# A change to a kernel

A Trainium2 kernel in raw Bass. Each change is traced through the code before it is run; then its result is given, and at the end why.

## The inputs

From the reference program:

~~~python
D_MODEL = 1024
BATCH = 1
SEQ = 512
DEPTH = 1
N_HEADS_A = 8
HEAD_DIM = 64
WIDTH_A = N_HEADS_A * HEAD_DIM
KV_RANK = 128
IDX_HEADS = 8
IDX_DIM = 64
TOPK_MAX = 256
N_HEADS_B = 8
WIDTH_B = N_HEADS_B * HEAD_DIM
BLOCK_Q = 128
N_BUCKETS = 32
MAX_EXACT = N_BUCKETS // 2
MAX_DISTANCE = 128
ATTN_SCALE = HEAD_DIM ** -0.5
IDX_SCALE = (IDX_HEADS ** -0.5) * (IDX_DIM ** -0.5)
N_GROUPS = 4
EXPERTS_PER_GROUP = 8
N_EXPERTS = N_GROUPS * EXPERTS_PER_GROUP
D_EXPERT = 256
TOP_K_INNER = 2
PLE_DIM = 256
EPS = 1e-6
_COLS = [
    ("q_a", WIDTH_A),
    ("c_kv", KV_RANK),
    ("q_idx", IDX_HEADS * IDX_DIM),
    ("k_idx", IDX_DIM),
    ("w_idx", IDX_HEADS),
    ("qkv_b", 3 * WIDTH_B),
    ("gate_a", D_MODEL),
    ("gate_b", D_MODEL),
]
IN_COLS = sum(c for _, c in _COLS)
DEPTH_2 = 2
GRID_W = 64
CTX_LEN = 256
N_MIXERS = 3
ROPE_BASE = 10000.0
Q_BLOCK = 128
N_MOD = 6
MLA_HEADS = 8
MLA_NOPE = 128
MLA_ROPE = 64
MLA_V = 128
MLA_Q_RANK = 384
MLA_KV_RANK = 256
def setup_inputs(seed=0):
    out = dict(first_inputs(seed))
    for name, value in second_inputs(seed + 1).items():
        if name != "x":
            out[name + "_2"] = value
    return out
def setup_inputs(seed=0):
    import zlib
    import numpy as np
    out = dict(_drawn_inputs(seed))
    spreads = {}
    factors = {'kv_norm': 2.857,
     'b_r1': 8.0,
     'b_r2': 6.365,
     'ple_norm': 5.958,
     'ctx_2': 3.842,
     'norm1_w_2': 6.856,
     'norm2_w_2': 6.493,
     'mla_q_norm_w_2': 8.0,
     'mla_kv_norm_w_2': 8.0,
     'mla_qn_w_2': 8.0,
     'mla_qr_w_2': 8.0,
     'mla_kn_w_2': 8.0,
     'mla_kr_w_2': 8.0,
     'hg_o_norm_w_2': 8.0}
    for name, (base, spread) in spreads.items():
        noise = np.random.default_rng([zlib.crc32(name.encode()), seed]).standard_normal(out[name].shape)
        drawn = base * np.exp(spread * noise) if base else spread * noise
        out[name] = jnp.asarray(drawn.astype(out[name].dtype))
    for name, factor in factors.items():
        out[name] = (out[name] * factor).astype(out[name].dtype)
    return out
~~~

## The kernel

This version passes the check below. Parts that the changes do not touch are left out, as marked.

~~~python
# ... lines 1 to 4 stand in the diff
F32 = mybir.dt.float32
F32R = mybir.dt.float32r
U32 = mybir.dt.uint32
ALU = mybir.AluOpType
ACT = mybir.ActivationFunctionType
AX = mybir.AxisListType.X
ds = bass.ds
P = 128
D = 1024
KD = D // P
T = 512
C = 256
N = T + C
QT = T // P
EPS = 1e-6
HEADS = 8
# ... lines 21 to 24 left out
N_EXP = 32
# ... lines 26 to 28 left out
PAIR = 2
BANK = 512
# ... lines 31 to 61 left out
def multiply(pe, out, lhs, rhs, start, stop):
    if not isinstance(lhs, Two):
        return pe.matmul(out, lhs, rhs, start=start, stop=stop)
    pe.matmul(out, lhs.high, rhs.high, start=start, stop=False)
    pe.matmul(out, lhs.high, rhs.low, start=False, stop=False)
# ... lines 67 to 73 stand in the diff
        self.eps = self.sb("eps", [P, 1])
        self.vec = self.sb("vectors", [P, VEC_COLS])
        self.mod = self.sb("modulation", [P, 2, 48, 2])
        self.gain = self.sb("gains", [P, 2, 2, KD, 2])
        self.ps = ctx.enter_context(nc.psum_tensor("ps", [P, 8, BANK], F32))
        self.raw = self.sb("weights", [P, PAIR, 2048])
        self.loaded = [[nc.alloc_semaphore(f"loaded{n}{j}") for j in range(PAIR)] for n in range(3)]
        self.psf = self.ps[:, :, :].rearrange("p b n -> p (b n)")
    def sb(self, name, shape, dt=F32):
        return self.ctx.enter_context(self.nc.sbuf_tensor(name, shape, dt))
    def sem(self, name):
        s = self.nc.alloc_semaphore(name)
        self.own.append(s)
        return s
    def two(self, own, name, shape):
        t = own.enter_context(self.nc.sbuf_tensor(name, [P, 2] + shape, F32R))
# ... lines 90 to 96 stand in the diff
        self.own = []
# ... lines 98 to 110 left out
GROUPS = [
# ... lines 112 to 126 left out
def prefetch(K, sp, n, j):
    if n < len(GROUPS):
        w, first, _, words = GROUPS[n][1][0]
# ... lines 130 to 146 left out
        self.groups, self.on_act, self.on_dve, self.after = groups, on_act, on_dve, after
# ... lines 148 to 155 left out
    taken = [K.sem(f"{name}_taken{j}") for j in range(PAIR)]
    lo, single = 0, [0, 0]
    for layer, (source, first, panels, words) in zip(layers, GROUPS[me][1]):
        layer.w, layer.first, layer.words = K.dram[source], first, words
# ... lines 160 to 170 left out
        block = own.enter_context(nc.Block())
# ... lines 172 to 240 left out
    for sem in loaded:
        nc.gpsimd.sem_clear(sem)
def linear(K, name, groups, on_act=None, on_dve=None):
# ... lines 244 to 259 left out
        def _(act):
            for src, dst in pairs:
                act.activation(dst.high, src, ACT.Copy).then_inc(raised, 1)
        @block.vector
        def _(dve):
            for n, (src, dst) in enumerate(pairs):
                if n % 3 < 2:
                    dve.wait_ge(raised, n + 1)
                    dve.tensor_tensor(dst.low, src, dst.high.bitcast(F32), ALU.subtract)
        @block.gpsimd
        def _(pool):
            for n, (src, dst) in enumerate(pairs):
                if n % 3 == 2:
                    pool.wait_ge(raised, n + 1)
                    pool.tensor_tensor(dst.low, src, dst.high.bitcast(F32), ALU.subtract)
# ... lines 275 to 277 left out
        here = K.sem(f"{name}_here")
        @block.sync
        def _(sp):
            for dst, src in pairs:
                sp.dma_start(dst, src).then_inc(here, 16)
            sp.wait_ge(here, 16 * len(pairs))
    K.end()
def rms(K, name, items, gain, shift=None, parts=None):
# ... lines 286 to 294 left out
        upto = [0]
        for item in items:
            upto.append(upto[-1] + len(item[0]))
        block = own.enter_context(nc.Block())
# ... lines 299 to 321 left out
        def _(pe):
            for n, (i, k) in enumerate(steps):
                _, _, c, _, rows = items[i]
                if k == 0 and i >= 4:
                    pe.wait_ge(rooted, i - 3)
                pe.wait_ge(squared, n + 1)
                pe.matmul(K.ps[0:rows, i % 4, 0:c], K.ones[0:rows, 0:rows], sqs[0:rows, n % 2, 0:c],
                          start=k == 0, stop=n + 1 == upto[i + 1]).then_inc(summed, 1)
# ... lines 330 to 349 left out
    R = len(items)
    spans = [(a, min(cols, a + BANK) - a) for a in range(0, cols, BANK)]
    names = ("cleared", "picked", "spread", "squared", "summed", "rooted", "inverted", "raised", "lowered", "back", "scaled")
    S = {n: K.sem(f"{name}_{n}") for n in names}
# ... lines 354 to 361 left out
        block = own.enter_context(nc.Block())
        @block.gpsimd
        def _(pool):
            for n, rows in enumerate(heights):
                pool.memset(pick[rows][:, :], 0.0).then_inc(S["cleared"], 1)
                pool.wait_ge(S["cleared"], n + 1)
                pool.memset(pick[rows][:, R - 1:R], 1.0 / rows).then_inc(S["picked"], 1)
# ... lines 369 to 411 left out
def norm_model(K, own, name, spans, gain, shift=None, room=None):
    h = K.two(own, f"{name}_h", [KD, sum(c for _, c in spans)])
    with ExitStack() as here:
        y = room or here.enter_context(K.nc.sbuf_tensor(f"{name}_y", [P, KD, N], F32))
        items = [([K.x[:, k, a:a + c] for k in range(KD)], [y[:, k, a:a + c] for k in range(KD)], c, D, P)
                 for a, c in spans]
        rms(K, name, items, gain, shift, parts=[[h[:, k, a:a + c] for k in range(KD)] for a, c in spans])
# ... lines 419 to 437 left out
def project_in(K, h, proj, gates, vb, widx):
# ... lines 439 to 442 left out
    def take_w(dve, m, banks, j):
        return dve.tensor_scalar(widx[:, :], banks[0][:, 0:QT * 8], (HEADS ** -0.5) * (HD ** -0.5), None, ALU.mult)
    groups = features_out(h, KD, 256, LAT)
    linears(K, "project", [Layer(groups, on_dve=copy_pair(proj)),
# ... lines 447 to 462 stand in the diff
            sp.dma_start(hot[:, :], d["buckets"]).then_inc(here, 16)
            sp.wait_ge(taken, 2 * HEADS)
            sp.dma_start(d["skew"][:, :, 0:SKEW].rearrange("h p n -> p h n"), rows).then_inc(stored, 16)
            sp.wait_ge(stored, 16)
# ... lines 467 to 489 stand in the diff
def half(h):
    return (h % 2) * HD, (h % 2 + 1) * HD
def select_keys(K, proj, widx, maskadd, cneg):
    nc = K.nc
    scored, positive, summed, chain = (K.sem(f"sel_{n}") for n in ("scored", "positive", "summed", "chain"))
    rel = K.flat[:, 0:2 * T].rearrange("p (b n) -> p b n", b=2)
# ... lines 496 to 502 stand in the diff
                a, b = half(h)
                if n >= 4:
                    pe.wait_ge(positive, n - 3)
                pe.matmul(K.ps[:, n % 4, 0:(i + 1) * P], proj[a:b, QIDX + h // 2, i * P:(i + 1) * P],
                          proj[a:b, KIDX, 0:(i + 1) * P], start=True, stop=True).then_inc(scored, 1)
        @block.scalar
        def _(act):
            for n, (i, h) in enumerate(tasks):
                act.wait_ge(scored, n + 1)
                if n >= 2:
                    act.wait_ge(summed, n - 1)
                act.activation(rel[:, n % 2, 0:(i + 1) * P], K.ps[:, n % 4, 0:(i + 1) * P],
                               ACT.Relu).then_inc(positive, 1)
# ... lines 516 to 542 left out
def attend(K, name, tasks, spare, heads, scale, values, out, bias=False):
    nc = K.nc
    names = ("scored", "masked", "shown", "maxed", "exped", "inverted", "turned", "copied", "valued", "outed", "chain")
    scored, masked, shown, maxed, exped, inverted, turned, copied, valued, outed, chain = (
# ... lines 547 to 560 left out
    with ExitStack() as own:
        small = own.enter_context(nc.sbuf_tensor(f"{name}_small", [P, 4, 4], F32))
        diag = own.enter_context(nc.sbuf_tensor(f"{name}_diag", [P, 2, P], F32))
        block = own.enter_context(nc.Block())
# ... lines 565 to 600 left out
            def _(pool):
                for n, (_, w, _, _, _, b, m) in enumerate(tasks):
                    if n >= 2:
                        pool.wait_ge(shown, n - 1)
                    pool.tensor_tensor(extra[n % 2][:, 0:w], b, m, ALU.add).then_inc(masked, 1)
# ... lines 606 to 653 left out
        def _(act):
            def exp(n):
                w = tasks[n][1]
                act.wait_ge(maxed, n + 1)
                if n >= 2:
                    act.wait_ge(turned, n - 1)
# ... lines 660 to 663 left out
            for n, (h, w, _, k0, q0, _, _) in enumerate(tasks):
                if n + 1 < len(tasks):
                    exp(n + 1)
                act.wait_ge(turned, n + 1)
                if h >= 2:
                    act.wait_ge(valued, h - 1)
                act.activation(turn[h % 2][:, k0:k0 + w // P, q0:q0 + P],
# ... lines 671 to 693 stand in the diff
    with ExitStack() as own:
        maskadd = own.enter_context(nc.sbuf_tensor("maskadd", [P, QT, T], F32))
        c_nat = own.enter_context(nc.sbuf_tensor("c_nat", [P, QT, P], F32))
        w_uk = own.enter_context(nc.sbuf_tensor("w_uk", [P, HEADS // 2, P], F32))
# ... lines 698 to 711 stand in the diff
        for h in range(HEADS):
            for i in range(QT):
                w = (i + 1) * P
                tasks.append((h, w, [(q_abs[:, h, i * P:w], proj[:, CKV, 0:w])], 0, i * P,
                              K.bias[:, h, T - w:T], maskadd[:, i, 0:w]))
# ... lines 717 to 721 left out
def stick_breaking(K, proj, vb, sneg, s01, upper, heads_out):
    nc = K.nc
    names = ("scored", "scaled", "folded", "faded", "softened", "masked", "summed", "logged", "weighed", "valued", "outed")
    scored, scaled, folded, faded, softened, masked, summed, logged, weighed, valued, outed = (
        K.sem(f"stick_{n}") for n in names)
    tasks = [(h, b) for h in range(HEADS) for b in reversed(range(QT))]
# ... lines 728 to 730 left out
    with nc.Block() as block:
        @block.tensor
        def _(pe):
            def scores(n):
                h, b = tasks[n]
                a, e = half(h)
                if n >= 3:
                    pe.wait_ge(scaled, n - 2)
                pe.matmul(K.ps[:, n % 3, b * P:T], proj[a:e, KB + h // 2, b * P:(b + 1) * P],
                          proj[a:e, QB + h // 2, b * P:T], start=True, stop=True).then_inc(scored, 1)
# ... lines 741 to 749 left out
            def value(h):
                a, e = half(h)
                pe.wait_ge(weighed, QT * (h + 1))
                if h >= 2:
                    pe.wait_ge(outed, h - 1)
                for b in range(QT):
# ... lines 756 to 767 stand in the diff
        @block.scalar
        def _(act):
            def soften(n):
                h, b = tasks[n]
                t = tmp[:, n % 4, b * P:T]
                act.wait_ge(scored, n + 1)
                if h >= 2:
                    act.wait_ge(valued, h - 1)
# ... lines 776 to 782 left out
                act.activation(t, t, ACT.Exp, scale=-1.0).then_inc(faded, 1)
                act.wait_ge(faded, n + 1)
                act.activation(t, t, ACT.Ln, bias=1.0).then_inc(softened, 1)
            def weigh(n):
                h, b = tasks[n]
                act.wait_ge(logged, n + 1)
# ... lines 789 to 797 stand in the diff
            steps = [0]
# ... lines 799 to 803 left out
            def plus(n):
# ... lines 805 to 812 left out
            def out(dve, h):
                a, e = half(h)
# ... lines 815 to 827 stand in the diff
    K.end()
def merge(K, heads_out, gates):
    d = K.dram
    with ExitStack() as own:
        merged = own.enter_context(K.nc.sbuf_tensor("merged", [P, KD, T], F32))
        with ExitStack() as here:
# ... lines 834 to 847 left out
def residual_of(K, name, acts, kc, width, spans, gate=None):
# ... lines 849 to 852 left out
def onto_residual(K, acts, kc, width, spans, gate=None, after=False):
# ... lines 854 to 866 left out
TILES = 2 * T // P + N_EXP - 1
# ... lines 868 to 876 left out
        hot, both = sb("hot", P, 2, QT, N_EXP), sb("both", P, QT, N_EXP)
# ... lines 878 to 881 left out
        before = sb("before", P, P)
        place, column = sb("place", P, PAIRS, P), sb("column", P, PAIRS, TILES)
        past, expert = sb("past", 1, TILES, N_EXP), sb("expert", 1, TILES)
        here, logit, chain, shifted, exped = (K.sem(f"route_{n}") for n in (
            "here", "logit", "chain", "shifted", "exped"))
        chosen, ranked, placed, listed = (K.sem(f"route_{n}") for n in ("chosen", "ranked", "placed", "listed"))
        block = own.enter_context(nc.Block())
        @block.sync
        def _(sp):
            for dst, src in ((w[:, :, :], d["w_route"]), (b[:, :], d["b_route"]), (counts[:, :], d["counts"]),
                             (before[:, :], d["masks"][:, 2, :])):
                sp.dma_start(dst, src).then_inc(here, 16)
# ... lines 894 to 912 left out
        def _(act):
            for q in range(QT):
                act.wait_ge(shifted, 2 * q + 1)
                act.activation(gexp[:, :], logits[:, q, 0:4], ACT.Exp, bias=small[:, 0:1],
                               accum_out=small[:, 1:2]).then_inc(exped, 1)
                act.wait_ge(shifted, 2 * q + 2)
                act.activation(small[:, 4:5], small[:, 3:4], ACT.Exp).then_inc(exped, 1)
# ... lines 920 to 1003 left out
    turned, act_took, dve_took, stored = (K.sem(f"rows_{n}") for n in ("turned", "act", "dve", "stored"))
    with ExitStack() as own:
        rows = own.enter_context(nc.sbuf_tensor("h_rows", [P, QT, D], F32))
        block = own.enter_context(nc.Block())
# ... lines 1008 to 1018 left out
        def _(act):
            for q in range(QT):
                act.wait_ge(turned, q + 1)
                act.activation(rows[:, q, 0:BANK], K.ps[:, (q % 2) * 2, :], ACT.Copy).then_inc(act_took, 1)
        @block.vector
        def _(dve):
            for q in range(QT):
                dve.wait_ge(turned, q + 1)
                dve.tensor_copy(rows[:, q, BANK:D], K.ps[:, (q % 2) * 2 + 1, :]).then_inc(dve_took, 1)
        @block.sync
        def _(sp):
            for q in range(QT):
                sp.wait_ge(act_took, q + 1)
                sp.wait_ge(dve_took, q + 1)
                sp.dma_start(d["h_rows"][q * P:(q + 1) * P, :], rows[:, q, :]).then_inc(stored, 16)
            sp.wait_ge(stored, 16 * QT)
# ... lines 1035 to 1054 left out
        index, rows, turned_h = sb("index", 1, dt=U32), sb("rows", D), sb("turned_h", KD, P)
# ... lines 1056 to 1060 left out
        indexed, turned, h_taken, upped, silued, rose, hid_turned, hid_taken, downed, y_act, y_dve, ready = (
            K.sem(f"moe_{n}") for n in ("indexed", "turned", "h_taken", "upped", "silued", "rose", "hid_turned",
                                        "hid_taken", "downed", "y_act", "y_dve", "ready"))
        block = own.enter_context(nc.Block())
# ... lines 1065 to 1185 left out
    weighed, mixed, turned, added = (K.sem(f"mix_{n}") for n in ("weighed", "mixed", "turned", "added"))
    gathered = [nc.alloc_semaphore(f"mix_gathered{n}") for n in range(PAIRS)]
    with ExitStack() as own:
        rows = own.enter_context(nc.sbuf_tensor("mix_rows", [P, PAIRS, D], F32))
        block = own.enter_context(nc.Block())
        @block.gpsimd
        def _(pool):
            for q in range(QT):
                for n in (q, QT + q):
                    pool.indirect_dma_start(rows[:, n, :], None, d["pair_rows"],
                                            bass.IndirectOffsetOnAxis(ap=plan.slot[:, n:n + 1], axis=0)
                                            ).then_inc(gathered[n], 16)
        @block.scalar
        def _(act):
            for q in range(QT):
                act.wait_ge(gathered[q], 16)
                act.activation(rows[:, q, :], rows[:, q, :], ACT.Copy, scale=plan.share[:, q:q + 1]).then_inc(weighed, 1)
# ... lines 1203 to 1301 left out
        rows = own.enter_context(nc.sbuf_tensor("ada_rows", [2, RING, BANK], F32))
        loaded, product, rowed, turned, added = (
            [K.sem(f"ada_{n}{j}") for j in range(RING)] for n in ("loaded", "product", "rowed", "turned", "added"))
# ... lines 1305 to 1307 left out
        block = own.enter_context(nc.Block())
        @block.sync
        def _(sp):
            with sp.Fori(0, panels // RING) as i:
                for j in range(RING):
                    sp.wait_ge(product[j], i + 1)
                    sp.dma_start(slots[:, j, :], d["ada"][i * RING + j]).then_inc(loaded[j], 16)
# ... lines 1315 to 1363 left out
        def _(dve):
            for layer in range(2):
                for n, scale in enumerate((SCALE1, SCALE2)):
                    at = VEC_AT[f"norm{n + 1}_{layer}"][0]
                    dve.scalar_tensor_tensor(out=K.gain[:, layer, n, :, :], in0=K.mod[:, layer, scale:scale + KD, :],
                                             scalar=1.0, op0=ALU.add, op1=ALU.mult,
                                             in1=K.vec[:, at:at + KD].unsqueeze(2).to_broadcast([P, KD, 2]))
def norm_modulated(K, own, layer, n, spans, room=None):
# ... lines 1372 to 1375 left out
def feed_forward(K, layer, spans):
    n = len(spans)
    with ExitStack() as own:
# ... lines 1379 to 1381 left out
        rose = own.enter_context(K.nc.sbuf_tensor(f"ff_rose{layer}", [P, PAIR, N], F32))
# ... lines 1383 to 1404 left out
    made, spun, sined, cosed = (K.sem(f"rope_{n}") for n in ("made", "spun", "sined", "cosed"))
    with ExitStack() as own:
        tmp = own.enter_context(nc.sbuf_tensor("rope_tmp", [64, 2, T], F32))
        block = own.enter_context(nc.Block())
        @block.tensor
        def _(pe):
            for n, t in enumerate(pairs):
                if n >= 4:
                    pe.wait_ge(sined, n - 3)
                pe.matmul(K.ps[0:64, n % 4, :], rot, t, start=True, stop=True).then_inc(made, 1)
        @block.vector
        def _(dve):
            for n, t in enumerate(pairs):
                dve.wait_ge(made, n + 1)
                dve.tensor_tensor(tmp[:, n % 2, :], K.ps[0:64, n % 4, :], sin, ALU.mult).then_inc(sined, 1)
                dve.tensor_tensor(t, t, cos, ALU.mult).then_inc(cosed, 1)
                dve.wait_ge(sined, n + 1)
                dve.wait_ge(cosed, n + 1)
                dve.tensor_tensor(t, t, tmp[:, n % 2, :], ALU.add)
# ... lines 1424 to 1445 left out
    def chunks(which, width, rows=P):
# ... lines 1447 to 1488 left out
    tasks = []
# ... lines 1490 to 1496 left out
        vh = [v[:, t, h * P:(h + 1) * P] for t in range(N // P)]
# ... lines 1498 to 1503 left out
CH = N // P
ORDER = ([4, 5, 0, 1, 2, 3], [5, 4, 3, 2, 1, 0])
LAST = (P - 1, 0)
HG_WORDS = 2 * (3 * N + 2 * T + 9 * P) + 2 * N + LEVELS * T
def recurrence(K, sig, q, inp, lb, masks):
# ... lines 1509 to 1514 left out
    kp = [part(N) for _ in range(2)]
    dec = [part(N) for _ in range(2)]
    key = [part(N) for _ in range(2)]
    qd = [part(T) for _ in range(2)]
    att = [part(T).rearrange("p (c t) -> p c t", c=QT) for _ in range(2)]
    state = [part(4 * P).rearrange("p (c t) -> p c t", c=4) for _ in range(2)]
    knat = [part(5 * P).rearrange("p (c t) -> p c t", c=5) for _ in range(2)]
    vh = part(N).rearrange("p (c t) -> p c t", c=CH)
# ... lines 1523 to 1526 left out
    S = {n: K.sem(f"hg_{n}") for n in names}
# ... lines 1528 to 1539 left out
    with ExitStack() as own:
        elast = own.enter_context(nc.sbuf_tensor("hg_elast", [P, 2, CH], F32))
        block = own.enter_context(nc.Block())
        @block.gpsimd
        def _(pool):
            for n in ("lastdiff", "diffed"):
                pool.sem_inc(S[n], 1)
            with pool.Fori(0, HEADS) as i:
                pool.wait_ge(S["vturned"], i + 1)
                pool.tensor_copy(vt[:, 0:T], inp[:, i, :])
                pool.tensor_copy(vt[:, T:N], K.x[:, i, T:N]).then_inc(S["vstaged"], 1)
# ... lines 1551 to 1560 stand in the diff
                        pool.tensor_tensor(eq, dq, middle(dec[r][:, 0:T], l, r), ALU.subtract)
                        pool.tensor_tensor(ek, middle(dec[r][:, 0:T], l, r), dk, ALU.subtract).then_inc(S["diffed"], 1)
        @block.scalar
        def _(act):
# ... lines 1565 to 1594 stand in the diff
                pe.wait_ge(S["vcopied"], i + 1 + 1)
                pe.wait_ge(S["knat"], i * 2 + r + 1 + 1)
                pe.wait_ge(S["spread"], i * STATES + r * 5 + 1)
                pe.wait_ge(S["outed"], i + 1)
                for n in range(5):
                    mm = pe.matmul(K.psf[:, 6 * BANK + n * P:6 * BANK + (n + 1) * P], knat[r][:, n, :],
# ... lines 1601 to 1604 left out
            with pe.Fori(0, HEADS) as i:
                pe.wait_ge(S["knat"], i * 2 + 1)
# ... lines 1607 to 1610 left out
                mm.then_inc(S["vturned"], 1)
                for r in range(2):
                    p0 = r * (LEVELS + 1)
                    pe.wait_ge(S["key"], i * 2 + r + 1 + 1)
                    pe.wait_ge(S["picked"], i * PRODUCTS + max(p0 - 3, 0) + 1)
                    for c in range(QT):
# ... lines 1617 to 1633 stand in the diff
                        for c in range(QT):
                            g = lev[:, l, c * P:(c + 1) * P]
# ... lines 1636 to 1639 left out
                pe.wait_ge(S["spread"], (i + 1) * STATES + 1)
                pe.wait_ge(S["outed"], i + 1)
                pe.wait_ge(S["qdec"], (i + 1) * 2 + 1)
                for c in range(QT):
                    terms = []
# ... lines 1645 to 1649 left out
                mm.then_inc(S["valued"], 1)
        @block.vector
        def _(dve):
# ... lines 1653 to 1657 left out
            with dve.Fori(0, HEADS) as i:
                for r in range(2):
                    dve.wait_ge(S["ln"], i * 2 + r + 1 + 1)
                    dve.wait_ge(S["diffed"], i * STEPS + 1)
                    dve.wait_ge(S["qexp"], i * 2 + 1)
# ... lines 1663 to 1669 left out
                    dve.wait_ge(S["product"], i * PRODUCTS + 1)
# ... lines 1671 to 1680 stand in the diff
                        qq, _ = sides(q[:, i, :], l, r)
                        _, kk = sides(key[r][:, 0:T], l, r)
                        dve.tensor_tensor(eq, eq, qq, ALU.mult)
                        dve.tensor_tensor(ek, ek, kk, ALU.mult).then_inc(S["grown"], 1)
                    def pick(p):
# ... lines 1686 to 1688 left out
                        mask = masks[:, r, p, :].unsqueeze(1).to_broadcast([P, QT, P])
# ... lines 1690 to 1701 stand in the diff
                        product = K.psf[:, 6 * BANK + n * P:6 * BANK + (n + 1) * P]
                        dve.wait_ge(S["stated"], i * 2 + r + 1 + 1)
                        if n:
                            dve.wait_ge(S["spread"], i * STATES + r * 5 + n + 1)
                            src = state[r][:, max(n - 2, 0), :]
                            dve.scalar_tensor_tensor(out=state[r][:, m, :], in0=src, scalar=elast[:, r, c:c + 1],
                                                     in1=product, op0=ALU.mult, op1=ALU.add).then_inc(S["spread"], 1)
                        else:
                            dve.tensor_copy(state[r][:, 0, :], product).then_inc(S["spread"], 1)
# ... lines 1711 to 1746 left out
        def _(dve):
            dve.tensor_tensor(lb[:, 2, :], K.vec[:, a1:a1 + 2 * HEADS], K.vec[:, a0:a0 + 2 * HEADS],
                              ALU.subtract).then_inc(subbed, 1)
            dve.wait_ge(sided, 2)
            dve.tensor_scalar(lb[:, 2, :], lb[:, 1, :], -1.0, None, ALU.mult)
        @block.scalar
        def _(act):
            act.wait_ge(subbed, 1)
            act.activation(lb[:, 0, :], lb[:, 2, :], ACT.Sigmoid).then_inc(sided, 1)
            act.activation(lb[:, 1, :], lb[:, 2, :], ACT.Sigmoid, scale=-1.0).then_inc(sided, 1)
# ... lines 1757 to 1763 left out
        def _(dve):
            for h in range(HEADS):
                dve.tensor_tensor(q[:, h, :], q[:, h, :], g[:, h, :], ALU.mult)
# ... lines 1767 to 1775 left out
        here = K.sem("start_here")
        @block.sync
        def _(sp):
            for dst, src in ((K.x[:, :, 0:T], d["x"]), (K.x[:, :, T:N], d["ctx"]), (K.vec[:, :], d["vec"]),
                             (K.ident[:, :], d["ident"])):
                sp.dma_start(dst, src).then_inc(here, 16)
            for j in range(PAIR):
                prefetch(K, sp, layer, j)
            sp.wait_ge(here, 64)
        @block.vector
        def _(dve):
            dve.memset(K.ones[:, :], 1.0)
            dve.memset(K.eps[:, :], EPS)
    K.end()
def program(nc, dram, out, upto=99, dump=None):
    with ExitStack() as ctx:
        K = Chip(nc, ctx, dram)
# ... lines 1793 to 1797 left out
        stored = nc.alloc_semaphore("out_stored")
        with nc.Block() as block:
            @block.sync
            def _(sp):
                sp.dma_start(out, K.x[:, :, 0:T]).then_inc(stored, 16)
                sp.wait_ge(stored, 16)
# ... lines 1804 to 1836 left out
def arrange(a):
# ... lines 1838 to 1883 left out
    for n, (at, cols) in VEC_AT.items():
        v = vecs[n]
        rows = min(P, v.size)
# ... lines 1887 to 1903 left out
    o["hg_in"] = panels(np.concatenate([part[n] for n in (1, 2, 0, 4, 3)], 1), P)
    o["hg_out"] = panels(a["hg_w_o_2"][0], 256)
    o["levels"] = level_masks()
    return o
OPTIONS = {}
def kernel(**inputs):
    import concourse.bacc as _bacc
    from concourse.bass_utils import run_bass_kernel_spmd as _run
    nc = _bacc.Bacc("TRN2", target_bir_lowering=False, num_devices=1)
    arrays, dram = {}, {}
    for name, a in arrange(inputs).items():
        arrays[f"in_{name}_dram"] = a
        dram[name] = nc.dram_tensor(f"in_{name}_dram", a.shape, mybir.dt.from_np(a.dtype), kind="ExternalInput").ap()
# ... lines 1917 to 1919 left out
    dram["h_rows"] = nc.dram_tensor("h_rows_dram", (T, D), F32).ap()
    dram["pair_rows"] = nc.dram_tensor("pair_rows_dram", (TILES * P, D), F32).ap()
# ... lines 1922 to 1926 left out
~~~

## The check

Each version is built for the chip and then run in the instruction-level simulator with its race detector on. The run must end, and the outputs must be finite and agree with the reference within bounds. A version can fail by a data race, a semaphore race, a deadlock, NaN or inf, wrong values, a read of memory that it has not written, or a refusal by the build. The simulator fills memory that was never written with NaN and refuses most reads of bytes that still belong to an earlier tile.

## Change 1, to the kernel above

~~~diff
--- before.py
+++ after.py
@@ -1,4 +1,4 @@
-from contextlib import ExitStack
+from contextlib import ExitStack, contextmanager, nullcontext
 import numpy as np
 import concourse.bass as bass
 from concourse import mybir
@@ -67,7 +67,7 @@
     return pe.matmul(out, lhs.low, rhs.high, start=False, stop=stop)
 class Chip:
     def __init__(self, nc, ctx, dram):
-        self.nc, self.ctx, self.dram, self.own = nc, ctx, dram, []
+        self.nc, self.ctx, self.dram, self.own, self.shared = nc, ctx, dram, [], None
         self.x = self.sb("residual", [P, KD, N])
         self.ones = self.sb("ones", [P, P])
         self.ident = self.sb("ident", [P, P])
@@ -90,7 +90,18 @@
         return Two(t[:, 0], t[:, 1])
     def scratch(self, own, name, words):
         self.flat = own.enter_context(self.nc.sbuf_tensor(name, [P, words], F32))[:, :]
+    @contextmanager
+    def together(self):
+        with self.nc.Block() as block:
+            self.shared = block
+            yield
+            self.shared = None
+        self.end()
+    def block(self):
+        return nullcontext(self.shared) if self.shared else self.nc.Block()
     def end(self):
+        if self.shared:
+            return
         for s in self.own:
             self.nc.gpsimd.sem_clear(s)
             self.nc.release_semaphore(s)
@@ -447,16 +458,15 @@
                            Layer(groups, on_act=activate_pair(gates, ACT.Sigmoid)),
                            Layer(tokens_out(h, QT, 256), on_dve=take_v),
                            Layer(tokens_out(h, QT, 8), on_dve=take_w)])
-def bias_tiles(K):
+def bias_tiles(K, own):
     nc, d = K.nc, K.dram
     made, taken, stored, back, here = (K.sem(f"bias_{n}") for n in ("made", "taken", "stored", "back", "here"))
-    with ExitStack() as own:
-        rel = own.enter_context(nc.sbuf_tensor("rel", [32, HEADS], F32))
-        wide = own.enter_context(nc.sbuf_tensor("rel_wide", [32, HEADS, P], F32))
-        hot = own.enter_context(nc.sbuf_tensor("bucket_hot", [32, SKEW], F32))
-        rows = K.flat[:, 0:HEADS * SKEW].rearrange("p (h n) -> p h n", h=HEADS)
-        spread = K.sem("bias_spread")
-        block = own.enter_context(nc.Block())
+    rel = own.enter_context(nc.sbuf_tensor("rel", [32, HEADS], F32))
+    wide = own.enter_context(nc.sbuf_tensor("rel_wide", [32, HEADS, P], F32))
+    hot = own.enter_context(nc.sbuf_tensor("bucket_hot", [32, SKEW], F32))
+    rows = K.flat[:, 4 * T + 8:4 * T + 8 + HEADS * SKEW].rearrange("p (h n) -> p h n", h=HEADS)
+    spread = K.sem("bias_spread")
+    with K.block() as block:
         @block.sync
         def _(sp):
             sp.dma_start(rel[:, :], d["rel_bias"]).then_inc(here, 16)
@@ -467,23 +477,25 @@
             skewed = d["skew_flat"][:, 0:P * SKEW].rearrange("h (p n) -> p h n", p=P)
             sp.dma_start(K.bias, skewed[:, :, P - 1:P - 1 + T]).then_inc(back, 16)
             sp.wait_ge(back, 16)
-        @block.vector
-        def _(dve):
-            dve.wait_ge(here, 32)
-            dve.tensor_copy(wide[:, :, :], rel[:, :].unsqueeze(2).to_broadcast([32, HEADS, P])).then_inc(spread, 1)
+        @block.gpsimd
+        def _(pool):
+            pool.wait_ge(here, 32)
+            pool.tensor_copy(wide[:, :, :], rel[:, :].unsqueeze(2).to_broadcast([32, HEADS, P])).then_inc(spread, 1)
+        @block.scalar
+        def _(act):
             for n in range(2 * HEADS):
                 h, half = divmod(n, 2)
-                dve.wait_ge(made, n + 1)
-                dve.tensor_copy(rows[:, h, half * SKEW // 2:(half + 1) * SKEW // 2],
-                                K.ps[:, n % 4, 0:SKEW // 2]).then_inc(taken, 1)
+                act.wait_ge(made, n + 1)
+                act.activation(rows[:, h, half * SKEW // 2:(half + 1) * SKEW // 2],
+                               K.ps[:, 4 + n % 2, 0:SKEW // 2], ACT.Copy).then_inc(taken, 1)
         @block.tensor
         def _(pe):
             pe.wait_ge(spread, 1)
             for n in range(2 * HEADS):
                 h, half = divmod(n, 2)
-                if n >= 4:
-                    pe.wait_ge(taken, n - 3)
-                pe.matmul(K.ps[:, n % 4, 0:SKEW // 2], wide[:, h, :], hot[:, half * SKEW // 2:(half + 1) * SKEW // 2],
+                if n >= 2:
+                    pe.wait_ge(taken, n - 1)
+                pe.matmul(K.ps[:, 4 + n % 2, 0:SKEW // 2], wide[:, h, :], hot[:, half * SKEW // 2:(half + 1) * SKEW // 2],
                           start=True, stop=True).then_inc(made, 1)
     K.end()
 SKEW = 640
@@ -496,7 +508,7 @@
     score = K.flat[:, 2 * T:4 * T].rearrange("p (b n) -> p b n", b=2)
     top = K.flat[:, 4 * T:4 * T + 8]
     tasks = [(i, h) for i in range(1, QT) for h in range(HEADS)]
-    with nc.Block() as block:
+    with K.block() as block:
         @block.tensor
         def _(pe):
             for n, (i, h) in enumerate(tasks):
@@ -671,23 +683,34 @@
                                K.psf[:, 4 * BANK:4 * BANK + w].rearrange("p (k q) -> p k q", q=P),
                                ACT.Copy).then_inc(copied, 1)
     K.end()
-def products(K, name, items):
-    nc = K.nc
-    made, taken = K.sem(f"{name}_made"), K.sem(f"{name}_taken")
-    with nc.Block() as block:
+def products(K, name, items, banks=range(8)):
+    made = K.sem(f"{name}_made")
+    engines = 1 if K.shared else 2
+    taken = [K.sem(f"{name}_taken{e}") for e in range(engines)]
+    room = len(banks)
+    with K.block() as block:
         @block.tensor
         def _(pe):
             for n, ((a, b), cols, terms, _) in enumerate(items):
-                if n >= 8:
-                    pe.wait_ge(taken, n - 7)
+                if n >= room:
+                    e = (n - room) % engines
+                    pe.wait_ge(taken[e], (n - room) // engines + 1)
                 for t, (lhs, rhs) in enumerate(terms):
-                    mm = pe.matmul(K.ps[a:b, n % 8, 0:cols], lhs, rhs, start=t == 0, stop=t == len(terms) - 1)
+                    mm = pe.matmul(K.ps[a:b, banks[n % room], 0:cols], lhs, rhs, start=t == 0, stop=t == len(terms) - 1)
                 mm.then_inc(made, 1)
-        @block.vector
-        def _(dve):
+        @block.scalar
+        def _(act):
             for n, ((a, b), cols, _, dst) in enumerate(items):
-                dve.wait_ge(made, n + 1)
-                dve.tensor_copy(dst, K.ps[a:b, n % 8, 0:cols]).then_inc(taken, 1)
+                if n % engines == 0:
+                    act.wait_ge(made, n + 1)
+                    act.activation(dst, K.ps[a:b, banks[n % room], 0:cols], ACT.Copy).then_inc(taken[0], 1)
+        if engines == 2:
+            @block.vector
+            def _(dve):
+                for n, ((a, b), cols, _, dst) in enumerate(items):
+                    if n % 2:
+                        dve.wait_ge(made, n + 1)
+                        dve.tensor_copy(dst, K.ps[a:b, banks[n % room], 0:cols]).then_inc(taken[1], 1)
     K.end()
 def sparse_attention(K, proj, widx, cneg, heads_out):
     nc, d = K.nc, K.dram
@@ -698,14 +721,16 @@
         w_uv = own.enter_context(nc.sbuf_tensor("w_uv", [P, HEADS, HD], F32))
         load(K, "load_uk", [(w_uk[:, :, :], d["w_uk"]), (w_uv[:, :, :], d["w_uv"])])
         rms(K, "kv_norm", [([proj[:, CKV, :]], [proj[:, CKV, :]], T, P, P)], lambda i, k: K.v("kv_norm"))
-        select_keys(K, proj, widx, maskadd, cneg)
-        bias_tiles(K)
         items = [((0, P), P, [(proj[:, CKV, q * P:(q + 1) * P], K.ident[:, :])], c_nat[:, q, :]) for q in range(QT)]
         q_abs = heads_out
         for h in range(HEADS):
             a, b = half(h)
             items.append(((0, P), T, [(w_uk[a:b, h // 2, :], proj[a:b, QA + h // 2, :])], q_abs[:, h, 0:T]))
-        products(K, "q_abs", items)
+        with ExitStack() as here:
+            with K.together():
+                select_keys(K, proj, widx, maskadd, cneg)
+                bias_tiles(K, here)
+                products(K, "q_abs", items, banks=(6, 7))
         def o_at(h):
             return proj[:, QA + h if h < 4 else QIDX + h - 4, :]
         tasks = []
@@ -756,12 +781,12 @@
                     mm = pe.matmul(K.ps[a:e, 6 + h % 2, b * P:T], vb[:, b, h * HD:(h + 1) * HD],
                                    z[:, h % 2, b, b * P:T], start=b == 0, stop=b == QT - 1)
                 mm.then_inc(valued, 1)
-            for n in range(2):
+            for n in range(3):
                 scores(n)
             for n, (h, b) in enumerate(tasks):
-                if n + 2 < len(tasks):
-                    scores(n + 2)
                 sums(n)
+                if n + 3 < len(tasks):
+                    scores(n + 3)
                 if b == 2 and h >= 1:
                     value(h - 1)
             value(HEADS - 1)
@@ -789,9 +814,10 @@
                 act.activation(z[:, h % 2, b, b * P:T], z[:, h % 2, b, b * P:T], ACT.Exp).then_inc(weighed, 1)
             act.preload_act_table_set(LOG_EXP)
             soften(0)
+            soften(1)
             for n in range(len(tasks)):
-                if n + 1 < len(tasks):
-                    soften(n + 1)
+                if n + 2 < len(tasks):
+                    soften(n + 2)
                 weigh(n)
         @block.vector
         def _(dve):
@@ -815,13 +841,14 @@
                 dve.wait_ge(valued, h + 1)
                 dve.tensor_copy(heads_out[a:e, 4 + h // 2, 0:T], K.ps[a:e, 6 + h % 2, :]).then_inc(outed, 1)
             plus(0)
+            plus(1)
             for n, (h, b) in enumerate(tasks):
-                if n + 1 < len(tasks):
-                    plus(n + 1)
                 dve.wait_ge(summed, n + 1)
                 zz, diag = z[:, h % 2, b, b * P:T], z[:, h % 2, b, b * P:(b + 1) * P]
                 link(dve.tensor_tensor(zz, zz, K.ps[:, 3 + n % 3, b * P:T], ALU.subtract))
                 dve.tensor_tensor(diag, diag, sneg, ALU.add).then_inc(logged, 1)
+                if n + 2 < len(tasks):
+                    plus(n + 2)
                 if b == 0 and h >= 1:
                     out(dve, h - 1)
             out(dve, HEADS - 1)
@@ -1551,10 +1578,11 @@
                 for r in range(2):
                     pool.wait_ge(S["scan"], i * 2 + r + 1 + 1)
                     d3 = dec[r].rearrange("p (c t) -> p c t", c=CH)
-                    pool.tensor_tensor(kp[r].rearrange("p (c t) -> p c t", c=CH),
-                                       d3[:, :, LAST[r]:LAST[r] + 1].to_broadcast([P, CH, P]), d3,
-                                       ALU.subtract).then_inc(S["lastdiff"], 1)
                     for l in range(LEVELS):
+                        if l == 2:
+                            pool.tensor_tensor(kp[r].rearrange("p (c t) -> p c t", c=CH),
+                                               d3[:, :, LAST[r]:LAST[r] + 1].to_broadcast([P, CH, P]), d3,
+                                               ALU.subtract).then_inc(S["lastdiff"], 1)
                         pool.wait_ge(S["product"], i * PRODUCTS + (l + 2 if r else 0) + 1)
                         dq, dk = sides(dec[r][:, 0:T], l, r)
                         eq, ek = sides(lev[:, l, :], l, r)
@@ -1565,30 +1593,39 @@
             act.preload_act_table_set(LOG_EXP)
             for n in ("ln", "qexp", "lastexp", "exped", "knat", "outed", "vcopied"):
                 act.sem_inc(S[n], 1)
-            with act.Fori(0, HEADS) as i:
-                act.wait_ge(S["valued"], i + 1)
-                act.wait_ge(S["vturned"], i + 1 + 1)
-                act.activation(vh.rearrange("p c t -> p (c t)"), K.psf[:, 4 * BANK:4 * BANK + N],
-                               ACT.Copy).then_inc(S["vcopied"], 1)
+            def out_of(i):
+                act.wait_ge(S["valued"], i + 1 + 1)
+                act.activation(q[:, i, :], K.ps[:, 7, :], ACT.Copy).then_inc(S["outed"], 1)
+            def head(i, first):
                 for r in range(2):
                     act.wait_ge(S["turned"], i * 2 + 1)
                     act.activation(kp[r], sig[:, r * HEADS + i, :], ACT.Ln, bias=lb[:, 0, ds(i + r * HEADS, 1)],
                                    scale=lb[:, 1, ds(i + r * HEADS, 1)]).then_inc(S["ln"], 1)
                 for r in range(2):
                     act.wait_ge(S["scan"], i * 2 + r + 1 + 1)
-                    act.activation(qd[r], dec[r][:, 0:T], ACT.Exp)
-                    act.activation(elast[:, r, :], dec[r].rearrange("p (c t) -> p c t", c=CH)[:, :, LAST[r]],
-                                   ACT.Exp).then_inc(S["qexp"], 1)
-                    act.wait_ge(S["lastdiff"], i * 2 + r + 1 + 1)
-                    act.activation(kp[r], kp[r], ACT.Exp).then_inc(S["lastexp"], 1)
                     for l in range(LEVELS):
+                        if l == 2:
+                            if r == 0:
+                                if not first:
+                                    out_of(i - 1)
+                                act.wait_ge(S["vturned"], i + 1 + 1)
+                                act.activation(vh.rearrange("p c t -> p (c t)"), K.psf[:, 4 * BANK:4 * BANK + N],
+                                               ACT.Copy).then_inc(S["vcopied"], 1)
+                            act.wait_ge(S["lastdiff"], i * 2 + r + 1 + 1)
+                            act.activation(kp[r], kp[r], ACT.Exp).then_inc(S["lastexp"], 1)
+                            act.activation(qd[r], dec[r][:, 0:T], ACT.Exp)
+                            act.activation(elast[:, r, :], dec[r].rearrange("p (c t) -> p c t", c=CH)[:, :, LAST[r]],
+                                           ACT.Exp).then_inc(S["qexp"], 1)
                         act.wait_ge(S["diffed"], i * STEPS + r * LEVELS + l + 1 + 1)
                         act.activation(lev[:, l, :], lev[:, l, :], ACT.Exp).then_inc(S["exped"], 1)
-                    act.wait_ge(S["turned"], i * 2 + r + 1 + 1)
-                    act.activation(knat[r].rearrange("p c t -> p (c t)"), K.psf[:, 4 * BANK:4 * BANK + 5 * P],
-                                   ACT.Copy).then_inc(S["knat"], 1)
-                act.wait_ge(S["valued"], i + 1 + 1)
-                act.activation(q[:, i, :], K.ps[:, 7, :], ACT.Copy).then_inc(S["outed"], 1)
+                        if l == 4:
+                            act.wait_ge(S["turned"], i * 2 + r + 1 + 1)
+                            act.activation(knat[r].rearrange("p c t -> p (c t)"), K.psf[:, 4 * BANK:4 * BANK + 5 * P],
+                                           ACT.Copy).then_inc(S["knat"], 1)
+            head(0, True)
+            with act.Fori(1, HEADS) as i:
+                head(i, False)
+            out_of(HEADS - 1)
         @block.tensor
         def _(pe):
             def states(i, r):
@@ -1617,17 +1654,18 @@
                         mm = pe.matmul(K.ps[:, p0 % 4, c * P:(c + 1) * P], key[r][:, c * P:(c + 1) * P],
                                        q[:, i, c * P:(c + 1) * P], start=True, stop=True)
                     mm.then_inc(S["product"], 1)
-                    pe.wait_ge(S["kprime"], i * 2 + r + 1 + 1)
-                    if r:
-                        pe.wait_ge(S["knat"], i * 2 + r + 1)
-                    else:
-                        pe.wait_ge(S["vcopied"], i + 1 + 1)
-                    for n in range(5):
-                        c = ORDER[r][n]
-                        mm = pe.transpose(K.psf[:, 4 * BANK + n * P:4 * BANK + (n + 1) * P],
-                                          kp[r][:, c * P:(c + 1) * P], K.ident[:, :])
-                    mm.then_inc(S["turned"], 1)
                     for l in range(LEVELS):
+                        if l == 2:
+                            pe.wait_ge(S["kprime"], i * 2 + r + 1 + 1)
+                            if r:
+                                pe.wait_ge(S["knat"], i * 2 + r + 1)
+                            else:
+                                pe.wait_ge(S["vcopied"], i + 1 + 1)
+                            for n in range(5):
+                                c = ORDER[r][n]
+                                mm = pe.transpose(K.psf[:, 4 * BANK + n * P:4 * BANK + (n + 1) * P],
+                                                  kp[r][:, c * P:(c + 1) * P], K.ident[:, :])
+                            mm.then_inc(S["turned"], 1)
                         p = p0 + 1 + l
                         pe.wait_ge(S["grown"], i * STEPS + r * LEVELS + l + 1 + 1)
                         pe.wait_ge(S["picked"], i * PRODUCTS + max(p - 3, 0) + 1)
@@ -1671,10 +1709,6 @@
                     dve.tensor_scalar(key[r], sig[:, r * HEADS + i, :], lb[:, 2, ds(i + r * HEADS, 1)],
                                       lb[:, 1, ds(i + r * HEADS, 1)], ALU.mult, ALU.add).then_inc(S["key"], 1)
                 for r in range(2):
-                    dve.wait_ge(S["lastexp"], i * 2 + r + 1 + 1)
-                    dve.wait_ge(S["key"], i * 2 + r + 1 + 1)
-                    dve.tensor_tensor(kp[r], kp[r], key[r], ALU.mult).then_inc(S["kprime"], 1)
-                    dve.tensor_tensor(qd[r], qd[r], q[:, i, :], ALU.mult).then_inc(S["qdec"], 1)
                     def grow(l):
                         dve.wait_ge(S["exped"], i * STEPS + r * LEVELS + l + 1 + 1)
                         eq, ek = sides(lev[:, l, :], l, r)
@@ -1690,12 +1724,18 @@
                         dve.copy_predicated(att[r], mask, K.ps[:, (r * (LEVELS + 1) + p) % 4, :].rearrange(
                             "p (c t) -> p c t", c=QT)).then_inc(S["picked"], 1)
                     dve.wait_ge(S["valued"], i + 1)
+                    dve.wait_ge(S["key"], i * 2 + r + 1 + 1)
                     grow(0)
                     pick(0)
                     for l in range(LEVELS):
                         if l + 1 < LEVELS:
                             grow(l + 1)
                         pick(l + 1)
+                        if l == 0:
+                            dve.wait_ge(S["lastexp"], i * 2 + r + 1 + 1)
+                            dve.tensor_tensor(kp[r], kp[r], key[r], ALU.mult).then_inc(S["kprime"], 1)
+                            dve.wait_ge(S["qexp"], i * 2 + r + 1 + 1)
+                            dve.tensor_tensor(qd[r], qd[r], q[:, i, :], ALU.mult).then_inc(S["qdec"], 1)
                     for n in range(5):
                         c = ORDER[r][n]
                         m = max(n - 1, 0)
~~~

### Trace

1. The hunks, in order.
- Imports and `Chip`: new `shared`, `together()`, `block()`, and an early return in `end()`.
- `bias_tiles`: takes `own`; `rows` moves to `K.flat[:, 2056:7176]`; the broadcast moves to gpsimd, evacuation to ACT; banks 4 and 5.
- `select_keys`: `K.block()`; banks 0 to 3, `K.flat[:, 0:2056]`.
- `products`: a `banks` argument, one or two evacuating engines, `taken` becomes a list.
- `sparse_attention`: the three phases share one Block.
- `stick_breaking`: PE, ACT and DVE call order.
- `recurrence`: pool moves `lastdiff` to l = 2; ACT peels head 0 and delays `out_of`; PE moves the kp transposes to l = 2; DVE moves `kprime`/`qdec` after `pick(1)`.

2. `together`. Do the semaphores get cleared while still in use? Inside, `end()` returns on `self.shared`, so `own` keeps all three phases' semaphores. `self.shared = None` precedes the Block's exit, and `self.end()` follows it. The clears come after the joint Block. `here` encloses `together`, so `rel`, `rel_wide` and `bucket_hot` outlive the Block. They stood beside `maskadd`, `c_nat`, `w_uk` and `w_uv` before as well, so there is no growth.

3. Shared-Block memory. ACT's relu and score staging use flat words 0 to 2055; `rows` starts at 4*512+8 = 2056 and ends at 7176. No overlap. Is `K.flat` 7176 words long in this layer? The `scratch` call is left out; the largest printed use was 5120. This stays open. `q_abs` goes to `heads_out` and `c_nat`; select reads the QIDX and KIDX columns, products read CKV and QA, and none of these is written by a printed line of the joint phase. `K.bias` and `q_abs` are both live later in `attend`, so they cannot share bytes.

4. Shared-Block order. PE runs 24 select matmuls, 16 bias, 12 products; ACT the same order. Bias n=0,1 go free to banks 4, 5; n=2 waits `taken` 1, which is ACT's read of n=0; n=15 waits 14, the read of n=13 in bank 5. Products n=2 waits `taken[0]` >= 1, n=11 waits 10, with bank 6+n%2. Bank sets 0-3, 4-5 and 6-7 are disjoint, so a PE write never meets an ACT read in one bank without a wait. PE's bias waits `spread`, which pool gives after `here` 32, so `hot` has landed as well. SP waits `taken` 16 = 2*HEADS. ACT's select tail waits only on PE select and `summed` from DVE; neither waits on bias or products. No cycle shows.

5. Operands. Pool's copy reads and writes SBUF only. ACT reads PSUM and writes fp32 SBUF; both are legal by the Trainium skill's page on PSUM. Several `@block.tensor` functions in one Block is a builder matter no printed line settles.

6. `products` with two engines, eight banks. An item n=8 would wait `taken[0]` >= 1, the drain of item 0; n=9 would wait `taken[1]` >= 1, item 1; n=11 would wait `taken[1]` >= 2, item 3. Parity matches the drain split since room is even. ACT and DVE read different banks at any time, as ACT takes the even items and DVE the odd ones, and room is even.

7. `stick_breaking`, PE. Old order: s0 s1 s2 S0 s3 S1. New order: s0 s1 s2 S0 s3 S1. Only `value` moves, to after `scores(n+3)`. `scores(n+3)` waits `scaled` n+1, task n, already needed by the sum before it. DVE: old plus0 plus1 log0 plus2; new the same, with `out` after `plus(n+2)`.

8. ACT there really changes: `soften(n)` now follows `weigh(n-3)` rather than `weigh(n-2)`. Does a slot `tmp[n%4]` get overwritten too soon? `weigh(n-3)` waits `logged` n-2, which follows `summed` of task n-3, so task n-4's sum is finished. Any longer-lived read would need its own wait in lines 776 to 782, left out; the old order did not cover one either. For `z`, `soften(4h)` waits `valued` h-1, i.e. `value(h-2)`, issued by PE after task 4h-3 and needing `weighed` 4h-4. ACT has done `weigh(4h-4)` before `soften(4h)`, so 4h-3 weighs exist. `soften(4h)` needs `scores(4h)`, issued after S(4h-3). For h=2: soften(8) needs `value(0)` after task 5, `weighed` 4, and ACT has done weigh 0 to 4. Free of deadlock. `plus(4h+5)` before `out(h-1)` needs `value(h-1)` through `soften`; that value waits only `outed` h-2, done two heads earlier.

9. Recurrence, head 0, r=0. Pool: diff l=0, l=1 on `product` >= 1 (preset), then kp subtract, `lastdiff`. ACT: Ln both r, exp lev 0, 1, then at l=2 `vturned` >= 2, vh copy, `lastdiff` >= 2, exp kp, qd, elast. DVE: grow0, pick0, grow1, pick1, then `lastexp`, `kprime`, `qexp`, `qdec`, grow2. PE: product 0, l=0 on grown 0, l=1 on grown 1, then `kprime` >= 2, `vcopied` >= 2, transposes into banks 4-5, `turned`. pick1 needs product 1 (l=0), which is before the transposes; pick2 needs l=1's, also before. ACT's knat copy at l=4 waits `turned`, which needs only `kprime`. The chain closes.

10. r=1. Pool's l=0 waits product count 3, r=0's first level. PE's transposes wait `knat` 2i+2, ACT's r=0 copy. That copy comes before ACT's r=1 work on the levels, so banks 4-5 are free. DVE waits `stated` after r=0's picks; the call of `states` is left out, but its `knat` wait is met at ACT's l=4, before ACT's `scan` wait for r=1.

11. Removed `valued` wait at ACT's head start. Readers of vh, qd and elast of the previous head must end first. Each is now written at l=2 after `out_of(i-1)`, which waits `valued` i+1. In head 1 that is 2, preset plus head 0's value; in head 7 it is 8. PE's value of head i-1 is in the prior iteration, so this cannot block. qd of r=1 comes still later. knat is written only after `turned` of this head, behind old `states` on PE.

12. `outed`. PE's `states(i,0)` waits `outed` i+1, supplied by ACT at l=2 of head i, which needs nothing from those states. Bank 7 is thus read before being overwritten. `q[:, i-1]` has finished all its reads. The tail `out_of(7)` waits `valued` 9, the preset plus eight.

13. kp and dec. Ln of head i still waits `turned` 2i+1. Pool's later kp subtract follows `scan`; DVE's next scan waits `diffed` and `qexp`, and it has met `lastexp`, so the moved read of `dec` is over. DVE reads qd only after `qexp`, on elast, the activation right behind qd in ACT's FIFO. `key` is waited for before grow0, its first reader on DVE.

14. Weighing. No printed line yields a race, cycle or unwritten read. The riskiest new access is ACT's late overwrite of vh and qd, closed by `act.wait_ge(S["valued"], i + 1 + 1)` in `out_of`. Remaining risk lies in the unseen length of `K.flat`, `tmp` reuse in unseen lines, and repeated engine functions in one Block. The forecast is a pass.

Verdict before the run: it passes the check (chance of passing: 73 in 100).

### Result

The version passed the check.

## Why change 1 passed

A near version failed with a data race:

~~~text
RaceCondition: Single-core race (core 0)
READ(hg_scratch) without proper synchronization with prior op WRITE(hg_scratch) which is Activation instruction #510, but this READ is only synchronized with Activation instructions through #509.
Prior Instruction I-6848 : ACT Activation out=[dt.float32@hg_scratch_set+4608:[[14080, 128], [1, 512]]] in=[dt.float32@hg_scratch_set+1536:[[14080, 128], [1, 512]], 0, 1, 0] func=ActivationFunctionType.Exp 
[cut]
~~~

From that version to this one (the hunks that bear on the fault; 11 others are left out):

~~~diff
--- before.py
+++ after.py
@@ -1710,4 +1735,5 @@
                             dve.wait_ge(S["lastexp"], i * 2 + r + 1 + 1)
                             dve.tensor_tensor(kp[r], kp[r], key[r], ALU.mult).then_inc(S["kprime"], 1)
+                            dve.wait_ge(S["qexp"], i * 2 + r + 1 + 1)
                             dve.tensor_tensor(qd[r], qd[r], q[:, i, :], ALU.mult).then_inc(S["qdec"], 1)
                     for n in range(5):
~~~

The easiest place to break was DVE's read of `qd` in `recurrence`. In the starting kernel ACT ran the `qd` exponential before `act.activation(kp[r], kp[r], ACT.Exp).then_inc(S["lastexp"], 1)`. DVE's wait on `lastexp` therefore covered `qd` too. This change issues the `kp` exponential first, then `qd`, then the `elast` one that increments `qexp`. `lastexp` no longer says anything about `qd`.

What keeps it right is `dve.wait_ge(S["qexp"], i * 2 + r + 1 + 1)` before `dve.tensor_tensor(qd[r], qd[r], q[:, i, :], ALU.mult)`. With the preset of one, the count reaches 2i+r+2 only after this pass's `elast` exponential, which stands behind `qd` on ACT. The Trainium skill's page on TensorE calls ACT's queue strict FIFO.

The near version lacks that wait. Its message says the read is synchronized through Activation #509 while the write is #510: consecutive instructions, as the `kp` and `qd` exponentials are. The write goes to offset 4608, 512 wide: `kp`, `dec` and `key` take 2*768 words each, so 4608 is `qd[0]`, and the input at 1536 is `dec[0]`. The reader is not named; it is likely the multiply. The deciding rule, that a cross-engine read needs synchronization that covers its writer, comes from the message.

On a chip. No chip run of this version is shown, and a pass in the simulator leaves that open.

The trace in hindsight. The forecast was right. Step 13 decided it: "DVE reads qd only after `qexp`", with `elast` behind `qd` on ACT. Step 14 nevertheless named vh and `qd` being overwritten as the riskiest access, not this read.

Step 8 counts one weigh too few in "so 4h-3 weighs exist" and "weigh 0 to 4", which hold only as lower bounds. `soften(m)` follows `weigh(m-3)`, so before `soften(4h)` weighs 0 to 4h-3 are issued, 4h-2 of them; for h=2, weigh 0 to 5. The conclusion stands. Two uses of "only" are false. In step 8, "that value waits only `outed` h-2" leaves out `weighed`: `value(h-1)` also waits for 4h weighs, which ACT issues before `soften(4h+4)`. In step 9, `turned` does not need "only `kprime`": PE also waits `vcopied` before the transposes of r=0, and ACT gives it at l=2, ahead of the `knat` copy. Neither changes the forecast.

Steps 3, 8, 10 and 13 leaned on left-out lines, and step 5 on how the builder treats a Block. The pass settles the length of `K.flat` and several functions per engine in one Block, and in the simulator the `tmp` reuse. The message's row of 14080 words gives LEVELS = (14080 - 10496) / 512 = 7, the guess in step 13.

To carry over. When instructions on one engine are reordered, recheck every wait on another engine that covered an earlier write only through issue order: here `lastexp` stopped covering `qd` once the `kp` exponential went first.
